# A change to a kernel

A Trainium2 kernel in Tile for eight cores. Each change is traced through the code before it is run; then its result is given, and at the end why.

## The inputs

From the reference program:

~~~python
D_MODEL = 1024
BATCH = 1
SEQ = 256
DEPTH = 2
GRID_W = 64
RET_HEADS = 4
RET_DK = 128
RET_DV = 256
NA_HEADS = 16
NA_DH = 64
NA_WIN_ROWS = 8
NA_WIN_COLS = 16
ML_HEADS = 4
ML_DK = 128
ML_DV = 256
ML_CONV_W = 5
CHUNK = 128
D_FF = -(-8 * D_MODEL // (3 * 256)) * 256
ROPE_BASE = 10000.0
EPS = 1e-6
N_BRANCH = 3
RET_QK = RET_HEADS * RET_DK
RET_V = RET_HEADS * RET_DV
NA_W = NA_HEADS * NA_DH
ML_QK = ML_HEADS * ML_DK
ML_V = ML_HEADS * ML_DV
IN_SPLITS = (RET_QK, RET_QK, RET_V, RET_V, NA_W, NA_W, NA_W, ML_QK, ML_QK, ML_V, ML_V, 4 * ML_HEADS, N_BRANCH * D_MODEL)
IN_W = sum(IN_SPLITS)
kernel_name = "hybrid_retention_natten_mlstm_encoder"
_drawn_inputs = setup_float32
def setup_float32(seed: int = 0) -> dict:
    key = jax.random.key(0)
    ks = jax.random.split(key, 24)
    f32 = jnp.float32
    def nrm(k, shape, scale):
        return jax.random.normal(k, shape, f32) * scale
    x = nrm(ks[0], (BATCH, SEQ, D_MODEL), 1.0)
    norm1_g = 1.0 + nrm(ks[1], (DEPTH, D_MODEL), 0.02)
    w_in = nrm(ks[2], (DEPTH, D_MODEL, IN_W), D_MODEL ** -0.5)
    gate_b = nrm(ks[3], (DEPTH, N_BRANCH * D_MODEL), 0.02)
    ret_base = jnp.log(2.0 ** (5.0 + jnp.arange(RET_HEADS, dtype=f32)) - 1.0)
    ret_decay_logit = ret_base[None, None, :] + nrm(ks[4], (DEPTH, 2, RET_HEADS), 0.1)
    na_rpb = nrm(ks[5], (DEPTH, NA_HEADS, 2 * NA_WIN_ROWS - 1, 2 * NA_WIN_COLS - 1), 0.02)
    ml_conv_w = nrm(ks[6], (DEPTH, ML_CONV_W, 2 * ML_QK), ML_CONV_W ** -0.5)
    ml_conv_b = nrm(ks[7], (DEPTH, 2 * ML_QK), 0.02)
    i_bias = nrm(ks[8], (DEPTH, 2, 1, ML_HEADS), 0.1)
    f_bias = jnp.linspace(3.0, 6.0, ML_HEADS, dtype=f32)[None, None, None, :] + nrm(ks[9], (DEPTH, 2, 1, ML_HEADS), 0.1)
    ml_gate_b = jnp.concatenate([i_bias, f_bias], axis=2)
    ml_norm_g = 1.0 + nrm(ks[10], (DEPTH, ML_V), 0.02)
    w_ret_o = nrm(ks[11], (DEPTH, RET_V, D_MODEL), RET_V ** -0.5)
    w_na_o = nrm(ks[12], (DEPTH, NA_W, D_MODEL), NA_W ** -0.5)
    w_ml_o = nrm(ks[13], (DEPTH, ML_V, D_MODEL), ML_V ** -0.5)
    w_out = nrm(ks[14], (DEPTH, D_MODEL, D_MODEL), D_MODEL ** -0.5)
    norm2_g = 1.0 + nrm(ks[15], (DEPTH, D_MODEL), 0.02)
    w_ffn_up = nrm(ks[16], (DEPTH, D_MODEL, 2 * D_FF), D_MODEL ** -0.5)
    w_ffn_down = nrm(ks[17], (DEPTH, D_FF, D_MODEL), D_FF ** -0.5)
    final_g = 1.0 + nrm(ks[18], (D_MODEL,), 0.02)
    return {"x": x, "norm1_g": norm1_g, "w_in": w_in, "gate_b": gate_b, "ret_decay_logit": ret_decay_logit,
            "na_rpb": na_rpb, "ml_conv_w": ml_conv_w, "ml_conv_b": ml_conv_b, "ml_gate_b": ml_gate_b,
            "ml_norm_g": ml_norm_g, "w_ret_o": w_ret_o, "w_na_o": w_na_o, "w_ml_o": w_ml_o, "w_out": w_out,
            "norm2_g": norm2_g, "w_ffn_up": w_ffn_up, "w_ffn_down": w_ffn_down, "final_g": final_g}
def setup_float32(seed=0):
    import zlib
    import numpy as np
    out = dict(_drawn_inputs(seed))
    spreads = {}
    factors = {'gate_b': 8.0,
     'na_rpb': 35.311,
     'ml_conv_b': 7.303,
     'ml_norm_g': 6.225,
     'norm2_g': 2.674,
     'final_g': 8.469}
    for name, (base, spread) in spreads.items():
        noise = np.random.default_rng([zlib.crc32(name.encode()), seed]).standard_normal(out[name].shape)
        drawn = base * np.exp(spread * noise) if base else spread * noise
        out[name] = __import__('jax').numpy.asarray(drawn.astype(out[name].dtype))
    for name, factor in factors.items():
        out[name] = (out[name] * factor).astype(out[name].dtype)
    return out
def setup_inputs():
    return {k: jnp.asarray(v).astype(jnp.bfloat16) for k, v in setup_float32(0).items()}
~~~

## The kernel

This version passes the check below. Parts that the changes do not touch are left out, as marked.

~~~python
import numpy as np
import ml_dtypes
import concourse.bass as bass
from concourse import mybir
BF = mybir.dt.bfloat16
F32 = mybir.dt.float32
ACT = mybir.ActivationFunctionType
ALU = mybir.AluOpType
AX = mybir.AxisListType
CORES = ("core_a", "core_b", "hbm")
DEPTH, T, D = 2, 256, 1024
FF = 352
EPS = 1e-6
BIG = 1.0e30
NF = 24
def input_shard_spec():
    return {
        "na_rpb": (None, CORES, None, None),
        "w_ret_o": (None, None, CORES),
        "w_na_o": (None, None, CORES),
        "w_ml_o": (None, None, CORES),
        "w_out": (None, None, CORES),
        "w_ffn_down": (None, CORES, None),
        "norm2_g": (None, CORES),
        "final_g": (CORES,),
    }
# ... lines 27 to 74 left out
def kernel(tc, ins, outs):
# ... lines 76 to 83 left out
    def order(later, earlier):
        tc.add_manual_dep(later.ins, earlier.ins.name,
                          mybir.DependencyInfo(mybir.DependencyClass.NoSync, mybir.DependencyReason.DATA), reason="order")
    from contextlib import ExitStack
    with ExitStack() as es:
# ... lines 89 to 93 left out
        s1 = es.enter_context(tc.sbuf_pool(name="work1", bufs=1))
        pm = es.enter_context(tc.psum_pool(name="pm", bufs=4))
        pa = es.enter_context(tc.psum_pool(name="pa", bufs=4))
        def mmt(shape, dt=F32, name="mm"):
            return pm.tile(shape, dt, name=name, tag="mm")
        def att(shape, dt=F32, name="at"):
            return pa.tile(shape, dt, name=name, tag="at")
        IB = cp.tile([128, 128], BF, name="IBT")
        d_id = nc.inline_tensor(np.eye(128, dtype=np.float32).astype(ml_dtypes.bfloat16), name="ident")
        nc.sync.dma_start(out=IB[:], in_=d_id[:, :])
        IB = IB[:]
        XTOK = cp.tile([128, 2, D], BF, name="XTOK")
# ... lines 106 to 108 left out
        VN1 = cp.tile([8, 128], BF, name="VN1")
# ... lines 110 to 113 left out
        PCF = cp.tile([128, NF], F32, name="PCF")
        PCB = cp.tile([128, 2048], BF, name="PCB")
        VR = cp.tile([35, 128], BF, name="VR")
        GBR = cp.tile([128, 48], BF, name="GBR")
# ... lines 118 to 126 left out
        JB, RB = PCB[:, 128:256], PCB[:, 256:384]
        WIN, WNEG = PCB[:, 384:448], PCB[:, 448:512]
        MKF, MKB = PCB[:, 512:640], PCB[:, 640:768]
        CA = PCB[:, 1024:1536].rearrange("p (a t) -> p a t", a=2)
        CS = PCB[:, 1536:2048].rearrange("p (a t) -> p a t", a=2)
        CF = cp.tile([128, 4, 128], F32, name="CF")
        nc.vector.memset(CF[:, 3, :], -1.0)
        IF, NU, NL, NO = (CF[:, i, :] for i in range(4))
        isml, isret, hml, hret = (PCF[:, i:i + 1] for i in range(4))
        hmlq = PCF[:, 16:17]
        ONE = cp.tile([128, 1], BF, name="ONE")
        nc.vector.memset(ONE[:], 1.0)
        LF = cp.tile([128, 2, 4], F32, name="LF")
        nc.vector.memset(LF[:], 0.0)
        FOUR = cp.tile([128, 1], BF, name="FOUR")
        nc.vector.memset(FOUR[:], 4.0)
        ONEF = cp.tile([1, 1], F32, name="ONEF")
        nc.vector.memset(ONEF[:], 1.0)
        NEGC = cp.tile([128, 1], F32, name="NEGC")
        nc.vector.memset(NEGC[:], -3.0e38)
        MH = cp.tile([128, 2], F32, name="MH")
        nc.vector.memset(MH[:], -0.5)
        WZ = cp.tile([128, 512], BF, name="WZ")
        nc.vector.memset(WZ[:], 0.0)
        GFB = cp.tile([128, 128], BF, name="GFB")
        GFF = cp.tile([128, 128], F32, name="GFF")
        PADQ = [ap_.tile([128, 2, T + 4], BF, name=f"PADQ{l}") for l in range(2)]
        for l in range(2):
            nc.vector.memset(PADQ[l][:], 0.0)
        W = []
        pend = []
        def feed(n, after=None):
            for _ in range(n):
                if not pend:
                    return
                for d in pend.pop(0)():
                    if after is not None:
                        tc.add_manual_dep(d.ins, after.ins.name, mybir.DependencyInfo(mybir.DependencyClass.Sync, mybir.DependencyReason.DATA), reason="throttle")
        for l in range(DEPTH):
# ... lines 166 to 168 left out
            def cols(off, n, wl=wl):
                return lambda: wl[:, :, bass.ds(off, n)]
            for name, shape in (("t1", [128, 8, 400]), ("qk", [128, 8, 256]), ("nqk", [128, 8, 256]), ("nb", [128, 2, 6, 64]),
# ... lines 172 to 174 left out
                w[name] = wp.tile(shape, BF, name=f"{name}{l}")
            def add(*parts):
                pend.append(lambda: [nc.sync.dma_start(out=dst, in_=src() if callable(src) else src) for dst, src in parts])
            add((w["t1"][:, :, 384:400], cols(9216, 16)))
            if l == 0:
                feed(1)
                nc.sync.dma_start(out=PCB[:], in_=d_pcb[:, :, :].rearrange("c p f -> p c f")[:, bass.ds(pid, 1), :].rearrange("p c f -> p (c f)"))
                XOT = cp.tile([128, 2, 128], BF, name="XOT")
# ... lines 183 to 209 left out
        EVX = ep.tile([128, 8, T], BF, name="EVX")
        EVX2 = ep.tile([128, 8, T], BF, name="EVX2")
        EVNA = ep.tile([128, 8, T], BF, name="EVNA")
        EVRM = [ep.tile([128, 8, 2, 128], BF, name=f"EVRM{i}") for i in range(2)]
        EVM = [ep.tile([128, 8, 128], BF, name=f"EVM{i}") for i in range(2)]
        EVD = [ep.tile([128, 8, 128], BF, name=f"EVD{i}") for i in range(2)]
        EVS2 = [ep.tile([128, 8], F32, name=f"EVS2{i}") for i in range(2)]
        EVS1 = [ep.tile([128, 8], F32, name=f"EVS1{i}") for i in range(2)]
        XT0 = ep.tile([128, 8, T], BF, name="XT0")
        RSC = ap_.tile([128, 2], F32, name="RSC")
        RSB = ap_.tile([128, T], F32, name="RSB")
        RSH2 = ap_.tile([128, 2], F32, name="RSH2")
        RQ2 = ap_.tile([128, 2], F32, name="RQ2")
        VG1 = cp.tile([128, 8], F32, name="VG1")
        VC = cp.tile([128, 35], F32, name="VC")
        SS = cp.tile([128, 2], F32, name="SS")
        GB4 = cp.tile([128, 2, 2, 2], F32, name="GB4")
        gt = cp.tile([128, 8, 4], F32, name="gt")
        gt2 = cp.tile([128, 4, 4], F32, name="gt2")
        gr2 = cp.tile([128, 4], F32, name="gr2")
        VT = cp.tile([128, 24], F32, name="VT")
        VTB = cp.tile([128, 20], BF, name="VTB")
        VH = cp.tile([128, 10], F32, name="VH")
        xo = ap_.tile([128, T], F32, name="xo")
        EPC = cp.tile([128, 2], F32, name="EPC")
        nc.vector.memset(EPC[:, 0:1], D * EPS / 8)
        nc.vector.memset(EPC[:, 1:2], 4 * D * EPS / 8)
        def rpow(dst, src):
            nc.gpsimd.tensor_tensor(out=dst, in0=src, in1=MH[:, 0:dst.shape[1]], op=ALU.pow)
        def stats_reduce(ev):
            s = sp.tile([128, 1], F32, name="ssum")
            nc.vector.tensor_reduce(out=s[:], in_=ev[:], axis=AX.X, op=ALU.add)
            return s[:]
        def build_dg(l, q, eng):
            if q == 0:
                W[l]["dg"] = wp.tile([128, 10, 128], BF, name=f"DG{l}")
            eng.tensor_tensor(out=W[l]["dg"][:, q * 5:q * 5 + 5, :], in0=IB.unsqueeze(1).to_broadcast([128, 5, 128]),
                              in1=VTB[:, q * 10 + l * 5:q * 10 + l * 5 + 5].unsqueeze(2).to_broadcast([128, 5, 128]), op=ALU.mult)
        def build_nb(l):
            eng = nc.gpsimd
            nbv = W[l]["nb"][:].rearrange("p h r c -> p (h r) c")
            eng.tensor_tensor(out=nbv, in0=nbv, in1=WNEG.unsqueeze(1).to_broadcast([128, 12, 64]), op=ALU.add)
        def build_ng(l):
            nc.gpsimd.tensor_scalar(out=W[l]["ng"][:], in0=W[l]["ng"][:], scalar1=hml, scalar2=None, op0=ALU.mult)
        def build_w4(l):
            W4 = s1.tile([128, 8, 4], BF, name="W4")
            w4t = s1.tile([128, 8, 4, 4], BF, name="w4t")
            nc.vector.tensor_tensor(out=w4t[:], in0=W[l]["t1"][:, :, 384:400].rearrange("p k (a h) -> p k a h", h=4),
                                    in1=PCF[:, 8:12].unsqueeze(1).unsqueeze(1).to_broadcast([128, 8, 4, 4]), op=ALU.mult)
            with nc.allow_low_precision("one-hot select"):
                nc.vector.tensor_reduce(out=W4[:], in_=w4t[:], axis=AX.X, op=ALU.add)
            W[l]["w4"] = W4
        def warm(n):
            ps = att([128, 512], F32, "warm")
            for _ in range(n):
                nc.tensor.matmul(ps[:], WZ[:, 0:128], WZ[:], start=True, stop=True)
        def table(name, after=None):
            pre = nc.scalar.preload_act_table_set(name)
            if after is not None:
                order(pre, after)
            return pre
# ... lines 271 to 273 left out
        junk = s1.tile([128, D], BF, name="junk", tag="P4")
# ... lines 275 to 302 left out
        nc.vector.tensor_tensor(out=g41, in0=g41, in1=gr2[:].unsqueeze(2), op=ALU.add)
        def setup_conv():
            vps = att([128, 24], BF, "vps")
            nc.tensor.transpose(vps[:], VR[0:24, :], IB[0:24, 0:24])
            nc.vector.tensor_scalar(out=VT[:], in0=vps[:], scalar1=isml, scalar2=None, op0=ALU.mult)
            ctr = VT[:, 0:20].rearrange("p (a k) -> p a k", k=5)[:, :, 2:3]
            nc.vector.tensor_scalar(out=ctr, in0=ctr, scalar1=isret, scalar2=None, op0=ALU.add)
            nc.vector.tensor_copy(VTB[:], VT[:, 0:20])
            build_dg(0, 0, nc.vector)
            build_dg(0, 1, nc.gpsimd)
            nc.vector.tensor_scalar(out=VH[:, 0:4], in0=VT[:, 20:24], scalar1=0.5, scalar2=None, op0=ALU.mult)
        def setup_rest():
            vps = att([128, 35], BF, "vps")
            nc.tensor.transpose(vps[:], VR[:], IB[0:35, 0:35])
            nc.vector.tensor_scalar(out=VH[:, 4:10], in0=vps[:, 24:30], scalar1=0.5, scalar2=None, op0=ALU.mult)
            nc.vector.tensor_scalar(out=VC[:, 30:35], in0=vps[:, 30:35], scalar1=32.0, scalar2=None, op0=ALU.mult)
            xps = att([128, T], BF, "xps")
            for b in range(2):
                nc.tensor.transpose(xps[:, b * 128:(b + 1) * 128], XOT[:, b, :], IB)
            nc.scalar.copy(xo[:], xps[:])
        last_act = None
        outs_sh = [EVNA[:], EVX2[:], EVX[:]] + [t[:] for t in EVRM + EVM + EVD + EVS2 + EVS1]
        with tc.collective(replica_groups=[list(range(8))], shared_outs=outs_sh, sems=30) as cc:
            for l in range(DEPTH):
                w = W[l]
                last = l == DEPTH - 1
                XT = EVX if last else XT0
                sem = list(cc.sems)[l * 15:l * 15 + 15]
                def bcast(dst, src, si, pat="R p f -> S p R f", kind="repeat"):
                    inc = cc.remote_dma_broadcast_einops(dst, src, remote_sem=sem[si], **{kind: pat})
                    cc.wait_inc(sem[si], inc, acquire=[dst])
                RSH = s1.tile([128, 2], F32, name="RSH")
                RSR = s1.tile([128, 2], F32, name="RSR")
                VN = s1.tile([128, 2, 384], BF, name="VN")
                G4 = s1.tile([128, 2, 4], F32, name="G4")
                nab = s1.tile([128, 2, 2], F32, name="nab")
                lg = s1.tile([128, 2, 2], F32, name="lg")
                MB_ = s1.tile([128, 2, T], F32, name="MB_")
                AC_ = s1.tile([128, 2, 2], F32, name="AC_")
                ARD = s1.tile([128, 4, 128], F32, name="ARD")
                WW = s1.tile([128, 6, 128], BF, name="WW")
                BC_ = s1.tile([128, 2, 2], F32, name="BC_")
                EM = s1.tile([128, 2, 2], F32, name="EM")
                U1 = s1.tile([128, 2, T], BF, name="U1")
                TH = s1.tile([128, 2, T], BF, name="TH")
                QK = s1.tile([128, 2, T], BF, name="QK")
                M2 = s1.tile([128, 2, T], BF, name="M2")
                NQK = s1.tile([128, 3, T], BF, name="NQK")
                RSBM = s1.tile([128, 2, T], F32, name="RSBM")
                P4 = s1.tile([128, 2, 2, T], BF, name="P4", tag="P4")
                SM = s1.tile([128, 2, 2], F32, name="SM")
                MXN = s1.tile([128, 2, 2], F32, name="MXN")
                RI = s1.tile([128, 2, 2], F32, name="RI")
                PT = s1.tile([128, 2, 2, T], BF, name="PT")
                YNA = s1.tile([128, T], BF, name="YNA")
                GS = s1.tile([128, 2, T], BF, name="GS")
                SW = s1.tile([128, 6, 128], BF, name="SW")
                DN = s1.tile([128, 4], F32, name="DN")
                mv = s1.tile([128, 2, 2], F32, name="mv")
                rv = s1.tile([128, 2], F32, name="rv")
                THM = s1.tile([128, 3, T], BF, name="THM")
                QKP = PADQ[l]
                P = {}
                def proj_t(wt, c0, ps):
                    for k in range(8):
                        nc.tensor.matmul(ps, wt[:, k, c0:c0 + 128], XT[:, k, :], start=(k == 0), stop=(k == 7))
                def gates(b):
                    if b == 0:
                        P["gp"] = att([128, 2, 4], F32, "gp")
                    for k in range(8):
                        nc.tensor.matmul(P["gp"][:, b, :], XT[:, k, b * 128:(b + 1) * 128], w["w4"][:, k, :],
                                         start=(k == 0), stop=(k == 7))
                def t1(b, k0=0, k1=8):
                    if k0 == 0:
                        P["t1", b] = mmt([128, 384], F32, "t1")
                    ps = P["t1", b]
                    for k in range(k0, k1):
                        nc.tensor.matmul(ps[:], XT[:, k, b * 128:(b + 1) * 128], w["t1"][:, k, 0:384],
                                         start=(k == 0), stop=(k == 7))
                def vn(b):
                    if b:
                        nc.scalar.mul(VN[:, b, :], P["t1", b][:], RSC[:, b:b + 1])
                    else:
                        nc.vector.tensor_scalar(out=VN[:, b, :], in0=P["t1", b][:], scalar1=RSC[:, b:b + 1], scalar2=None, op0=ALU.mult)
                def stats(b):
                    rpow(RSC[:, b:b + 1], stats_reduce(EVS1[b]))
                def rsb_mm():
                    ps = P["rsb"] = att([128, T], F32, "rsps")
                    for b in range(2):
                        nc.tensor.matmul(ps[:, b * 128:(b + 1) * 128], RSC[:, b:b + 1].to_broadcast([128, 128]), IF, start=True, stop=True)
                def rsb_ev():
                    nc.vector.tensor_copy(RSB[:], P["rsb"][:])
                def small():
                    nc.gpsimd.tensor_scalar(out=RSH[:], in0=RSC[:], scalar1=0.5, scalar2=None, op0=ALU.mult)
                    nc.gpsimd.tensor_scalar(out=RSR[:], in0=RSC[:], scalar1=hret, scalar2=None, op0=ALU.mult)
                def g4(b):
                    nc.vector.scalar_tensor_tensor(out=G4[:, b, :], in0=P["gp"][:, b, :], scalar=RSC[:, b:b + 1],
                                                   in1=GB4[:, l].rearrange("p a b -> p (a b)"), op0=ALU.mult, op1=ALU.add)
                def lf():
                    xg = G4[:].rearrange("p b (d t) -> p b d t", t=2)[:, :, :, 1]
                    nc.vector.scalar_tensor_tensor(out=nab[:], in0=xg, scalar=-1.0, in1=xg, op0=ALU.mult, op1=ALU.min)
                    nc.scalar.activation(lg[:], nab[:], ACT.Exp)
                    e2 = nc.scalar.activation(lg[:], lg[:], ACT.Ln, bias=1.0)
                    table("exp_and_others", e2)
                    nc.vector.scalar_tensor_tensor(out=LF[:, :, 0:2].rearrange("p d b -> p b d"), in0=xg, scalar=0.0, in1=lg[:], op0=ALU.min, op1=ALU.subtract)
                def qk(i):
                    if i == 0:
                        P["qk"] = mmt([128, 2, T], F32, "qk")
                    proj_t(w["qk"], i * 128, P["qk"][:, i, :])
                def qkp():
                    nc.vector.tensor_tensor(out=QKP[:, :, 2:2 + T], in0=P["qk"][:], in1=RSB[:].unsqueeze(1).to_broadcast([128, 2, T]), op=ALU.mult)
                def arow():
                    bcp = att([128, 2, 2], F32, "bcp")
                    bcf = bcp[:].rearrange("p a b -> p (a b)")
                    lff = LF[:].rearrange("p a b -> p (a b)")
                    nc.tensor.matmul(bcf, NU, lff[:, 0:4], start=True, stop=False)
                    nc.tensor.matmul(bcf[:, 2:4], NL, lff[:, 4:6], start=False, stop=False)
                    nc.tensor.matmul(bcf[:, 1:3], NO, lff[:, 0:6:5], start=False, stop=True)
                    nc.vector.tensor_tensor(out=AC_[:], in0=bcp[:], in1=G4[:].rearrange("p b (d t) -> p t d b", t=2)[:, 0], op=ALU.add)
                def arow2():
                    ps = P["arow"] = att([128, 2, T], F32, "arow")
                    for d in range(2):
                        for b in range(2):
                            nc.tensor.matmul(ps[:, d, b * 128:(b + 1) * 128], AC_[:, d, b:b + 1].to_broadcast([128, 128]), IF, start=True, stop=True)
                def scan(d):
                    if d == 0:
                        nc.vector.tensor_tensor_scan(out=MB_[:, 0, :], data0=NEGC[:].to_broadcast([128, T]), data1=P["arow"][:, 0, :], initial=-3.0e38, op0=ALU.max, op1=ALU.max)
                    else:
                        P["scan"] = nc.vector.tensor_tensor_scan(out=MB_[:, 1, ::-1], data0=NEGC[:].to_broadcast([128, T]), data1=P["arow"][:, 1, ::-1], initial=-3.0e38, op0=ALU.max, op1=ALU.max)
                def ard():
                    nc.scalar.activation(WW[:, 4, :], MB_[:, 0, 128:256], ACT.Exp, bias=AC_[:, 0, 0:1], scale=-1.0)
                    nc.scalar.activation(WW[:, 5, :], MB_[:, 1, 0:128], ACT.Exp, bias=AC_[:, 1, 1:2], scale=-1.0)
                    for d in range(2):
                        for b in range(2):
                            nc.vector.scalar_tensor_tensor(out=ARD[:, d * 2 + b, :], in0=MB_[:, d, b * 128:(b + 1) * 128],
                                                           scalar=AC_[:, d, b:b + 1], in1=MKF if d == 0 else MKB, op0=ALU.subtract, op1=ALU.max)
                def wwx():
                    nc.scalar.activation(WW[:, 0:4, :], ARD[:], ACT.Exp, scale=-1.0)
                def mcp():
                    ps = P["mcp"] = att([128, 2, 2], F32, "mcp")
                    for d in range(2):
                        for b in range(2):
                            nc.tensor.matmul(ps[:, d, b:b + 1], MB_[0:1, d, b * 128:(b + 1) * 128], ONEF[:], start=True, stop=True)
                def emx():
                    nc.vector.tensor_tensor(out=BC_[:], in0=AC_[:], in1=G4[:].rearrange("p b (d t) -> p t d b", t=2)[:, 0], op=ALU.subtract)
                    nc.vector.tensor_tensor(out=BC_[:], in0=BC_[:], in1=P["mcp"][:], op=ALU.subtract)
                    nc.scalar.activation(EM[:], BC_[:], ACT.Exp)
                def conv():
                    u1 = P["u1"] = mmt([128, 2, T], F32, "u1")
                    for i in range(2):
                        for k in range(5):
                            nc.tensor.matmul(u1[:, i, :], w["dg"][:, i * 5 + k, :], QKP[:, i, k:k + T], start=(k == 0), stop=(k == 4))
                    u2 = P["u2"] = mmt([128, 2, T], F32, "u2")
                    nc.tensor.matmul(u2[:], RB, QKP[:, :, 2:2 + T], start=True, stop=True)
                def th():
                    for i in range(2):
                        ci = l * 2 + i
                        nc.scalar.activation(TH[:, i, :], P["u1"][:, i, :], ACT.Tanh, bias=VH[:, ci:ci + 1], scale=0.5)
                    for i in range(2):
                        ci = l * 2 + i
                        nc.scalar.activation(U1[:, i, :], P["u1"][:, i, :], ACT.Identity, bias=VT[:, 20 + ci:21 + ci])
                def qkx():
                    nc.vector.tensor_tensor(out=M2[:], in0=P["u2"][:], in1=CS, op=ALU.mult)
                    for i in range(2):
                        nc.vector.scalar_tensor_tensor(out=TH[:, i, :], in0=TH[:, i, :], scalar=hmlq if i == 0 else hml, in1=CA[:, i, :], op0=ALU.mult, op1=ALU.add)
                    nc.vector.tensor_tensor(out=TH[:], in0=TH[:], in1=U1[:], op=ALU.mult)
                    nc.vector.tensor_tensor(out=QK[:], in0=TH[:], in1=M2[:], op=ALU.add)
                def stm():
                    st = P["st"] = att([128, 2, T], F32, "st")
                    for jb in range(2):
                        nc.tensor.matmul(st[:, jb, :], QK[:, 1, jb * 128:(jb + 1) * 128], QK[:, 0, :], start=True, stop=True)
                def nqk():
                    ps = P["nqk"] = mmt([128, 2, T], F32, "nqk")
                    for i in range(2):
                        proj_t(w["nqk"], i * 128, ps[:, i, :])
                def rsbm():
                    for h in range(2):
                        nc.scalar.mul(RSBM[:, h, :], P["rsb"][:], PCF[:, 17 + h:18 + h])
                def nqke():
                    nc.vector.tensor_tensor(out=NQK[:, 0:2, :], in0=P["nqk"][:, 0, :].unsqueeze(1).to_broadcast([128, 2, T]), in1=RSBM[:], op=ALU.mult)
                    nc.vector.tensor_tensor(out=NQK[:, 2, :], in0=P["nqk"][:, 1, :], in1=RSB[:], op=ALU.mult)
                def score(h):
                    ps = P["S", h] = att([128, 2, T], F32, "S")
                    for qb in range(2):
                        nc.tensor.matmul(ps[:, qb, :], NQK[:, h, qb * 128:(qb + 1) * 128], NQK[:, 2, :], start=True, stop=False)
                        nc.tensor.matmul(ps[:, qb, :], JB, w["nb"][:, h, 2 - 2 * qb:6 - 2 * qb, :].rearrange("p r c -> p (r c)"),
                                         start=False, stop=True)
                def smax(h):
                    ps = P["S", h]
                    P["mx"] = nc.vector.tensor_reduce(out=MXN[:, h, :], in_=ps[:], axis=AX.X, op=ALU.max, negate=True)
                    for qb in range(2):
                        nc.scalar.activation(P4[:, h, qb, :], ps[:, qb, :], ACT.Exp, bias=MXN[:, h, qb:qb + 1],
                                             accum_out=SM[:, h, qb:qb + 1])
                def sdiv(h):
                    nc.vector.reciprocal(RI[:, h, :], SM[:, h, :])
                    for qb in range(2):
                        nc.vector.tensor_scalar(out=P4[:, h, qb, :], in0=P4[:, h, qb, :], scalar1=RI[:, h, qb:qb + 1],
                                                scalar2=None, op0=ALU.mult)
                def ptr(h):
                    pt = att([128, 2, T], BF, "pt")
                    for kb in range(2):
                        for qb in range(2):
                            nc.tensor.transpose(pt[:, kb, qb * 128:(qb + 1) * 128], P4[:, h, qb, kb * 128:(kb + 1) * 128], IB)
                    if h:
                        nc.vector.tensor_copy(PT[:, h], pt[:])
                    else:
                        nc.scalar.copy(PT[:, h], pt[:])
                def pvm(h):
                    if h == 0:
                        P["pv"] = att([128, T], F32, "pv")
                    for kb in range(2):
                        nc.tensor.matmul(P["pv"][h * 64:(h + 1) * 64, :], VN[:, kb, 256 + h * 64:256 + (h + 1) * 64],
                                         PT[:, h, kb, :], start=(kb == 0), stop=(kb == 1))
                def yna_c():
                    P["yna"] = nc.scalar.copy(YNA[:], P["pv"][:])
                def yna_b():
                    bcast(EVNA[:], YNA[:], 0)
                def gproj(b):
                    ps = P["g", b] = mmt([128, T], F32, "gp")
                    for k in range(8):
                        nc.tensor.matmul(ps[:], XT[:, k, b * 128:(b + 1) * 128], w["g"][:, k, :], start=(k == 0), stop=(k == 7))
                def gate(b):
                    ps = P["g", b]
                    tg = sp.tile([128, T], BF, name="tg")
                    nc.scalar.activation(tg[:], ps[:], ACT.Tanh, scale=RSH[:, b:b + 1])
                    gg = sp.tile([128, T], BF, name="gg")
                    nc.vector.scalar_tensor_tensor(out=gg[:], in0=ps[:], scalar=RSR[:, b:b + 1], in1=w["ng"][:], op0=ALU.mult, op1=ALU.add)
                    nc.vector.scalar_tensor_tensor(out=GS[:, b, :], in0=tg[:], scalar=1.0, in1=gg[:], op0=ALU.add, op1=ALU.mult)
                def swx():
                    st = P["st"]
                    std = bass.AP(st[:].tensor, st[:].offset, [list(st[:].ap[0]), [384, 2], [1, 128]])
                    nc.vector.tensor_tensor(out=SW[:, 4:6, :], in0=st[:].rearrange("p a (b c) -> p (a b) c", c=128)[:, 1:3, :], in1=WW[:, 4:6, :], op=ALU.mult)
                    for d in range(2):
                        nc.vector.tensor_tensor(out=SW[:, d * 2:d * 2 + 2, :], in0=std, in1=WW[:, d * 2:d * 2 + 2, :], op=ALU.mult)
                TERMS = {(0, 0): [(0, 0)], (0, 1): [(0, 4), (1, 1)], (1, 0): [(0, 2), (1, 5)], (1, 1): [(1, 3)]}
                def denm():
                    den = P["den"] = att([128, 4], F32, "den")
                    for ib in range(2):
                        for d in range(2):
                            tt = TERMS[(d, ib)]
                            for n_, (jb, o) in enumerate(tt):
                                nc.tensor.matmul(den[:, d * 2 + ib:d * 2 + ib + 1], SW[:, o, :], ONE[:], start=(n_ == 0), stop=(n_ == len(tt) - 1))
                def numm(ib):
                    nm = P["num", ib] = mmt([128, 2, T], F32, "num")
                    for d in range(2):
                        tt = TERMS[(d, ib)]
                        for n_, (jb, o) in enumerate(tt):
                            nc.tensor.matmul(nm[:, d, :], SW[:, o, :], VN[:, jb, 0:256], start=(n_ == 0), stop=(n_ == len(tt) - 1))
                def dnx():
                    den = P["den"]
                    nc.vector.scalar_tensor_tensor(out=DN[:], in0=den[:], scalar=-1.0, in1=EM[:].rearrange("p a b -> p (a b)"), op0=ALU.mult, op1=ALU.max)
                    nc.vector.tensor_tensor(out=DN[:], in0=den[:], in1=DN[:], op=ALU.max)
                    nc.vector.reciprocal(DN[:], DN[:])
                    nc.vector.tensor_scalar(out=DN[:], in0=DN[:], scalar1=isml, scalar2=isret, op0=ALU.mult, op1=ALU.add)
                def hha(ib):
                    hh = P["hh", ib] = sp.tile([128, T], F32, name="hh")
                    nc.scalar.mul(hh[:], P["num", ib][:, 0, :], DN[:, ib:ib + 1])
                def hhx(ib):
                    nm, hh = P["num", ib], P["hh", ib]
                    nc.vector.scalar_tensor_tensor(out=hh[:], in0=nm[:, 1, :], scalar=DN[:, 2 + ib:3 + ib], in1=hh[:],
                                                   op0=ALU.mult, op1=ALU.add)
                    bs = sp.tile([128, 6], F32, name="bs")
                    nc.vector.bn_stats(out=bs[:], in_=hh[:])
                    nc.vector.bn_aggr(out=mv[:, ib, :], in_=bs[:])
                def rvx(ib):
                    nc.gpsimd.tensor_scalar(out=rv[:, ib:ib + 1], in0=mv[:, ib, 1:2], scalar1=EPS, scalar2=None, op0=ALU.add)
                    nc.gpsimd.tensor_tensor(out=rv[:, ib:ib + 1], in0=rv[:, ib:ib + 1], in1=MH[:, 0:1], op=ALU.pow)
                    dg = P["dgr", ib] = sp.tile([128, 128], BF, name="dgr")
                    nc.gpsimd.tensor_scalar(out=dg[:], in0=IB, scalar1=rv[:, ib:ib + 1], scalar2=None, op0=ALU.mult)
                def lnx(ib):
                    hn = P["hn", ib] = sp.tile([128, T], BF, name="hn")
                    nc.vector.scalar_tensor_tensor(out=hn[:], in0=P["hh", ib][:], scalar=mv[:, ib, 0:1], in1=GS[:, ib, :], op0=ALU.subtract, op1=ALU.mult)
                def lny(ib):
                    yp = att([128, 2, 128], F32, "yp")
                    for s in range(2):
                        nc.tensor.matmul(yp[:, s, :], P["hn", ib][:].rearrange("p (c s) -> p s c", s=2)[:, s, :], P["dgr", ib][:], start=True, stop=True)
                    YT = sp.tile([128, 2, 128], BF, name="YT")
                    P["yt"] = nc.scalar.copy(YT[:], yp[:])
                    bcast(EVRM[ib][:].rearrange("p r s t -> p r (s t)"), YT[:].rearrange("p s t -> p (s t)"), 1 + ib)
                def mixm(b):
                    ps = P["mix", b] = mmt([128, T], F32, "mix")
                    proj_t(w["mix"], b * 128, ps[:])
                def mixe(b):
                    ms = sp.tile([128, T], BF, name="ms")
                    nc.vector.tensor_tensor(out=ms[:], in0=P["mix", b][:], in1=RSB[:], op=ALU.mult)
                    ci = 4 + l * 3 + b
                    nc.scalar.activation(THM[:, b, :], ms[:], ACT.Tanh, bias=VH[:, ci:ci + 1], scale=0.5)
                if not last:
                    gates(0)
                    gates(1)
                    nc.gpsimd.tensor_copy(CF[:, 1:3, :], PCB[:, 768:1024].rearrange("p (a b) -> p a b", a=2))
                    rsb_mm()
                    g4(0)
                    g4(1)
                    lf()
                    rsb_ev()
                    small()
                    gq.dma_start(out=VR[24:30, :], in_=ins["gate_b"].rearrange("l (b c) -> (l b) c", b=3)[:, bass.ds(pid * 128, 128)])
                    gq.dma_start(out=VR[30:32, :], in_=ins["norm1_g"][:, bass.ds(pid * 128, 128)])
                    gq.dma_start(out=VR[32:34, :], in_=ins["norm2_g"][:, :])
                    gq.dma_start(out=VR[34:35, :], in_=ins["final_g"].rearrange("(a c) -> a c", a=1))
                    gq.dma_start(out=GFB[:], in_=ins["final_g"][:].partition_broadcast(128))
                    warm(3)
                    arow()
                    qk(0)
                    setup_conv()
                    arow2()
                    rsbm()
                    qk(1)
                else:
                    table("natural_log_exp_and_others", last_act)
                    stats(0)
                    gates(0)
                    g4(0)
                    stats(1)
                    gates(1)
                    qk(0)
                    g4(1)
                    lf()
                    rsb_mm()
                    rsb_ev()
                    small()
                    arow()
                    qk(1)
                    rsbm()
                    qkp()
                    arow2()
                scan(0)
                scan(1)
                if last:
                    feed(10, P["scan"])
                else:
                    qkp()
                conv()
                mcp()
                ard()
                nqk()
                build_nb(l)
                build_ng(l)
                if last:
                    nc.gpsimd.tensor_scalar(out=GFF[:], in0=GFB[:], scalar1=32.0, scalar2=None, op0=ALU.mult)
                th()
                wwx()
                qkx()
                nqke()
                emx()
                t1(0, 0, 3)
                stm()
                t1(0, 3, 6)
                score(0)
                score(1)
                t1(0, 6, 8)
                t1(1)
                swx()
                smax(0)
                smax(1)
                vn(0)
                vn(1)
                sdiv(0)
                denm()
                numm(0)
                numm(1)
                dnx()
                sdiv(1)
                hha(0)
                hha(1)
                ptr(0)
                hhx(0)
                ptr(1)
                hhx(1)
                gproj(0)
                pvm(0)
                pvm(1)
                yna_c()
                yna_b()
                rvx(0)
                rvx(1)
                if not last:
                    setup_rest()
                if not last:
                    feed(2, P["yna"])
                gproj(1)
                gate(0)
                lnx(0)
                mixm(0)
                gate(1)
                lny(0)
                lnx(1)
                mixm(1)
                lny(1)
                mixm(2)
                if not last:
                    feed(2, P["yt"])
                mixe(0)
# ... lines 697 to 704 left out
                for hf in range(2):
# ... lines 706 to 711 left out
                    zz = sp.tile([128, 3, 128], BF, name="zz")
                    nc.vector.scalar_tensor_tensor(out=zz[:], in0=THM[:, :, hf * 128:(hf + 1) * 128], scalar=1.0, in1=z[:], op0=ALU.add, op1=ALU.mult)
                    mg = sp.tile([128, 128], BF, name="mg")
                    nc.vector.tensor_tensor(out=mg[:], in0=zz[:, 0, :], in1=zz[:, 1, :], op=ALU.add)
                    mgi = nc.vector.tensor_tensor(out=mg[:], in0=mg[:], in1=zz[:, 2, :], op=ALU.add)
                    bcast(EVM[hf][:], mg[:], 3 + hf)
                warm(7)
                def push_q(hf):
                    tsl = slice(hf * 128, hf * 128 + 128)
                    sq = P["sq", hf] = sp.tile([128, 128], BF, name="sq")
                    nc.scalar.activation(sq[:], xo[:, tsl], ACT.Square)
                def push_s(hf, dsts, ssi, ec):
                    sq = P["sq", hf]
                    sps = att([128, 1], F32, "sps")
                    nc.tensor.matmul(sps[:], sq[:], (FOUR if ec else ONE)[:], start=True, stop=True)
                    sv = sp.tile([128, 1], F32, name="sv")
                    nc.scalar.activation(sv[:], sps[:], ACT.Identity, bias=EPC[:, ec:ec + 1])
                    bcast(dsts[:].unsqueeze(2), sv[:], ssi)
                def push_x(hf, gcol, dst, si):
                    tsl = slice(hf * 128, hf * 128 + 128)
                    xg_ = sp.tile([128, 128], BF, name="xgm")
                    P["xg"] = nc.vector.tensor_scalar(out=xg_[:], in0=xo[:, tsl], scalar1=gcol, scalar2=None, op0=ALU.mult)
                    bcast(dst, xg_[:], si)
                    push_q(hf)
# ... lines 736 to 746 left out
                A = {}
                def fstats(hf):
                    rpow(RSH2[:, hf:hf + 1], stats_reduce(EVS2[hf]))
                    nc.gpsimd.tensor_tensor(out=RQ2[:, hf:hf + 1], in0=RSH2[:, hf:hf + 1], in1=RSH2[:, hf:hf + 1], op=ALU.mult)
                def fup(hf, au):
                    ps = A[hf, au] = mmt([128, FF], F32, "up")
                    for k in range(8):
                        nc.tensor.matmul(ps[:], EVX2[:, k, hf * 128:(hf + 1) * 128], w["up"][:, k, au * FF:(au + 1) * FF], start=(k == 0), stop=(k == 7))
                def fa(hf):
                    ta = A[hf, "ta"] = sp.tile([128, FF], BF, name="ta")
                    ti = nc.scalar.activation(ta[:], A[hf, 0][:], ACT.Tanh, scale=RSH2[:, hf:hf + 1])
                    nc.vector.scalar_tensor_tensor(out=ta[:], in0=ta[:], scalar=1.0, in1=A[hf, 0][:], op0=ALU.add, op1=ALU.mult)
                    return ti
                def fu(hf):
                    ac = A[hf, "ac"] = sp.tile([128, FF], BF, name="ac")
                    nc.vector.scalar_tensor_tensor(out=ac[:], in0=A[hf, 1][:], scalar=RQ2[:, hf:hf + 1], in1=A[hf, "ta"][:], op0=ALU.mult, op1=ALU.mult)
                def ft(hf):
                    ac = A[hf, "ac"]
                    at3 = att([128, 3, 128], BF, "at3")
                    for m in range(3):
                        n = 128 if m < 2 else 96
                        nc.tensor.transpose(at3[0:n, m, :], ac[:, m * 128:m * 128 + n], IB)
                    act = A[hf, "act"] = sp.tile([128, 3, 128], BF, name="act")
                    nc.vector.tensor_copy(act[:, 0:2, :], at3[:, 0:2, :])
                    nc.scalar.copy(act[0:96, 2, :], at3[0:96, 2, :])
                def fdown(hf, s4):
                    act = A[hf, "act"]
                    if s4 == 0:
                        A[hf, "DM"] = sp.tile([128, 8, 128], BF, name="DM")
                    DM = A[hf, "DM"]
# ... lines 777 to 790 left out
                fu(0)
                if not last:
                    build_dg(1, 0, nc.gpsimd)
                fstats(1)
                if not last:
                    build_dg(1, 1, nc.gpsimd)
                    build_w4(1)
                fup(1, 0)
# ... lines 799 to 808 left out
                if last:
                    xkp = att([128, 2, 128], F32, "xkp")
                    for hf in range(2):
                        nc.tensor.matmul(xkp[:, hf, :], xo[:, hf * 128:(hf + 1) * 128], IF, start=True, stop=True)
                    XOK = s1.tile([128, 2, 128], F32, name="XOK")
                    nc.scalar.copy(XOK[:], xkp[:])
                else:
                    warm(4)
                for hf in range(2):
                    tsl = slice(hf * 128, hf * 128 + 128)
                    ps = mmt([128, 128], F32, "xs")
                    if not last:
                        for r in range(8):
                            nc.tensor.matmul(ps[:], EVD[hf][:, r, :], IB, start=(r == 0), stop=(r == 7))
                        nc.vector.scalar_tensor_tensor(out=xo[:, tsl], in0=ps[:], scalar=2.0, in1=xo[:, tsl], op0=ALU.mult, op1=ALU.add)
                        push_x(hf, VC[:, 31:32], EVX[:, :, tsl], 11 + hf)
                        push_s(hf, EVS1[hf], 13 + hf, 0)
                        warm(3 + 2 * hf)
                    else:
                        for r in range(8):
                            nc.tensor.matmul(ps[:], IB, EVD[hf][:, r, :], start=(r == 0), stop=(r == 7))
                        xk = sp.tile([128, 128], F32, name="xk")
                        nc.vector.scalar_tensor_tensor(out=xk[:], in0=ps[:], scalar=2.0, in1=XOK[:, hf, :], op0=ALU.mult, op1=ALU.add)
                        sqk = sp.tile([128, 128], BF, name="sqk")
                        sv = sp.tile([128, 1], F32, name="sv")
                        nc.scalar.activation(sqk[:], xk[:], ACT.Square, accum_out=sv[:])
                        xt = sp.tile([128, 128], BF, name="xt")
                        nc.vector.tensor_tensor(out=xt[:], in0=xk[:], in1=GFF[:], op=ALU.mult)
                        nc.vector.tensor_scalar(out=sv[:], in0=sv[:], scalar1=EPC[:, 0:1], scalar2=None, op0=ALU.add)
                        bcast(EVS1[hf][:].unsqueeze(2), sv[:], 13 + hf)
                        bcast(EVX[:, :, tsl], xt[:], 11 + hf)
                if not last:
                    feed(5, P["xg"])
                else:
                    for hf in range(2):
                        rpow(RSC[:, hf:hf + 1], stats_reduce(EVS1[hf]))
                    for hf in range(2):
                        ob = sp.tile([128, D], BF, name="ob")
                        nc.vector.tensor_scalar(out=ob[:].rearrange("p (r c) -> p r c", r=8), in0=EVX[:, :, hf * 128:(hf + 1) * 128], scalar1=RSC[:, hf:hf + 1], scalar2=None, op0=ALU.mult)
                        nc.sync.dma_start(out=out[0, hf * 128:(hf + 1) * 128, :], in_=ob[:])
~~~

## The check

Each version is built for the chip and then run in the instruction-level simulator with its race detector on. The run must end, and the outputs must be finite and agree with the reference within bounds. A version can fail by a data race, a semaphore race, a deadlock, NaN or inf, wrong values, a read of memory that it has not written, or a refusal by the build. The simulator fills memory that was never written with NaN and refuses most reads of bytes that still belong to an earlier tile. Tile gives a tile its slot at its first write; tiles of one tag take their slots in the order in which the code first writes them, while other ready work may be reordered; a deadlock over slots is found when the kernel is built.

## Change 1, to the kernel above

~~~diff
--- before.py
+++ after.py
@@ -353,7 +353,6 @@
                 SM = s1.tile([128, 2, 2], F32, name="SM")
                 MXN = s1.tile([128, 2, 2], F32, name="MXN")
                 RI = s1.tile([128, 2, 2], F32, name="RI")
-                PT = s1.tile([128, 2, 2, T], BF, name="PT")
                 YNA = s1.tile([128, T], BF, name="YNA")
                 GS = s1.tile([128, 2, T], BF, name="GS")
                 SW = s1.tile([128, 6, 128], BF, name="SW")
@@ -380,10 +379,7 @@
                         nc.tensor.matmul(ps[:], XT[:, k, b * 128:(b + 1) * 128], w["t1"][:, k, 0:384],
                                          start=(k == 0), stop=(k == 7))
                 def vn(b):
-                    if b:
-                        nc.scalar.mul(VN[:, b, :], P["t1", b][:], RSC[:, b:b + 1])
-                    else:
-                        nc.vector.tensor_scalar(out=VN[:, b, :], in0=P["t1", b][:], scalar1=RSC[:, b:b + 1], scalar2=None, op0=ALU.mult)
+                    nc.vector.tensor_scalar(out=VN[:, b, :], in0=P["t1", b][:], scalar1=RSC[:, b:b + 1], scalar2=None, op0=ALU.mult)
                 def stats(b):
                     rpow(RSC[:, b:b + 1], stats_reduce(EVS1[b]))
                 def rsb_mm():
@@ -439,13 +435,14 @@
                 def wwx():
                     nc.scalar.activation(WW[:, 0:4, :], ARD[:], ACT.Exp, scale=-1.0)
                 def mcp():
-                    ps = P["mcp"] = att([128, 2, 2], F32, "mcp")
-                    for d in range(2):
-                        for b in range(2):
-                            nc.tensor.matmul(ps[:, d, b:b + 1], MB_[0:1, d, b * 128:(b + 1) * 128], ONEF[:], start=True, stop=True)
+                    dgm = s1.tile([128, 4, 128], F32, name="dgm", tag="PTD")
+                    nc.gpsimd.tensor_tensor(out=dgm[:], in0=MB_[:].rearrange("p d (b i) -> p (d b) i", i=128),
+                                            in1=IF.unsqueeze(1).to_broadcast([128, 4, 128]), op=ALU.mult)
+                    P['dgm'] = dgm
                 def emx():
-                    nc.vector.tensor_tensor(out=BC_[:], in0=AC_[:], in1=G4[:].rearrange("p b (d t) -> p t d b", t=2)[:, 0], op=ALU.subtract)
-                    nc.vector.tensor_tensor(out=BC_[:], in0=BC_[:], in1=P["mcp"][:], op=ALU.subtract)
+                    nc.vector.tensor_reduce(out=BC_[:].rearrange("p d b -> p (d b)"), in_=P['dgm'][:], axis=AX.X, op=ALU.add)
+                    nc.gpsimd.tensor_tensor(out=BC_[:], in0=AC_[:], in1=BC_[:], op=ALU.subtract)
+                    nc.gpsimd.tensor_tensor(out=BC_[:], in0=BC_[:], in1=G4[:].rearrange("p b (d t) -> p t d b", t=2)[:, 0], op=ALU.subtract)
                     nc.scalar.activation(EM[:], BC_[:], ACT.Exp)
                 def conv():
                     u1 = P["u1"] = mmt([128, 2, T], F32, "u1")
@@ -499,20 +496,22 @@
                         nc.vector.tensor_scalar(out=P4[:, h, qb, :], in0=P4[:, h, qb, :], scalar1=RI[:, h, qb:qb + 1],
                                                 scalar2=None, op0=ALU.mult)
                 def ptr(h):
-                    pt = att([128, 2, T], BF, "pt")
+                    if h == 0:
+                        P["PT"] = s1.tile([128, 2, 2, T], BF, name="PT", tag="PTD")
+                    pt = P["pt", h] = att([128, 2, T], BF, "pt")
                     for kb in range(2):
                         for qb in range(2):
                             nc.tensor.transpose(pt[:, kb, qb * 128:(qb + 1) * 128], P4[:, h, qb, kb * 128:(kb + 1) * 128], IB)
-                    if h:
-                        nc.vector.tensor_copy(PT[:, h], pt[:])
-                    else:
-                        nc.scalar.copy(PT[:, h], pt[:])
+                    if h == 0:
+                        nc.scalar.copy(P["PT"][:, h], pt[:])
+                def ptc(h):
+                    nc.vector.tensor_copy(P["PT"][:, h], P["pt", h][:])
                 def pvm(h):
                     if h == 0:
                         P["pv"] = att([128, T], F32, "pv")
                     for kb in range(2):
                         nc.tensor.matmul(P["pv"][h * 64:(h + 1) * 64, :], VN[:, kb, 256 + h * 64:256 + (h + 1) * 64],
-                                         PT[:, h, kb, :], start=(kb == 0), stop=(kb == 1))
+                                         P["PT"][:, h, kb, :], start=(kb == 0), stop=(kb == 1))
                 def yna_c():
                     P["yna"] = nc.scalar.copy(YNA[:], P["pv"][:])
                 def yna_b():
@@ -527,7 +526,9 @@
                     nc.scalar.activation(tg[:], ps[:], ACT.Tanh, scale=RSH[:, b:b + 1])
                     gg = sp.tile([128, T], BF, name="gg")
                     nc.vector.scalar_tensor_tensor(out=gg[:], in0=ps[:], scalar=RSR[:, b:b + 1], in1=w["ng"][:], op0=ALU.mult, op1=ALU.add)
-                    nc.vector.scalar_tensor_tensor(out=GS[:, b, :], in0=tg[:], scalar=1.0, in1=gg[:], op0=ALU.add, op1=ALU.mult)
+                    P["tg", b], P["gg", b] = tg, gg
+                def gsx(b):
+                    nc.vector.scalar_tensor_tensor(out=GS[:, b, :], in0=P["tg", b][:], scalar=1.0, in1=P["gg", b][:], op0=ALU.add, op1=ALU.mult)
                 def swx():
                     st = P["st"]
                     std = bass.AP(st[:].tensor, st[:].offset, [list(st[:].ap[0]), [384, 2], [1, 128]])
@@ -591,6 +592,7 @@
                     gates(0)
                     gates(1)
                     nc.gpsimd.tensor_copy(CF[:, 1:3, :], PCB[:, 768:1024].rearrange("p (a b) -> p a b", a=2))
+                    setup_conv()
                     rsb_mm()
                     g4(0)
                     g4(1)
@@ -605,14 +607,15 @@
                     warm(3)
                     arow()
                     qk(0)
-                    setup_conv()
+                    qk(1)
+                    rsbm()
+                    qkp()
                     arow2()
-                    rsbm()
-                    qk(1)
                 else:
                     table("natural_log_exp_and_others", last_act)
                     stats(0)
                     gates(0)
+                    warm(2)
                     g4(0)
                     stats(1)
                     gates(1)
@@ -631,13 +634,11 @@
                 scan(1)
                 if last:
                     feed(10, P["scan"])
-                else:
-                    qkp()
                 conv()
-                mcp()
                 ard()
                 nqk()
                 build_nb(l)
+                mcp()
                 build_ng(l)
                 if last:
                     nc.gpsimd.tensor_scalar(out=GFF[:], in0=GFB[:], scalar1=32.0, scalar2=None, op0=ALU.mult)
@@ -651,41 +652,43 @@
                 t1(0, 3, 6)
                 score(0)
                 score(1)
+                denm()
                 t1(0, 6, 8)
                 t1(1)
                 swx()
                 smax(0)
                 smax(1)
+                dnx()
                 vn(0)
+                sdiv(0)
                 vn(1)
-                sdiv(0)
-                denm()
+                gproj(0)
                 numm(0)
                 numm(1)
-                dnx()
                 sdiv(1)
+                gate(0)
+                gsx(0)
                 hha(0)
                 hha(1)
                 ptr(0)
+                ptr(1)
                 hhx(0)
-                ptr(1)
+                rvx(0)
+                ptc(1)
                 hhx(1)
-                gproj(0)
                 pvm(0)
                 pvm(1)
+                gproj(1)
                 yna_c()
                 yna_b()
-                rvx(0)
                 rvx(1)
                 if not last:
                     setup_rest()
-                if not last:
                     feed(2, P["yna"])
-                gproj(1)
-                gate(0)
                 lnx(0)
+                gate(1)
+                gsx(1)
                 mixm(0)
-                gate(1)
                 lny(0)
                 lnx(1)
                 mixm(1)
@@ -823,7 +826,7 @@
                         nc.vector.scalar_tensor_tensor(out=xo[:, tsl], in0=ps[:], scalar=2.0, in1=xo[:, tsl], op0=ALU.mult, op1=ALU.add)
                         push_x(hf, VC[:, 31:32], EVX[:, :, tsl], 11 + hf)
                         push_s(hf, EVS1[hf], 13 + hf, 0)
-                        warm(3 + 2 * hf)
+                        warm(3 + hf)
                     else:
                         for r in range(8):
                             nc.tensor.matmul(ps[:], IB, EVD[hf][:, r, :], start=(r == 0), stop=(r == 7))
~~~

### Trace

1. The diff, hunk by hunk.
 - The per-layer `PT` tile goes away.
 - `vn(b)` becomes VectorE `tensor_scalar` for both blocks (PSUM `t1` into `VN`).
 - `mcp` drops its PSUM tile and four matmuls; it writes `dgm` [128,4,128] F32 in tag `PTD` on GpSimd. `emx` reduces `dgm` into `BC_`, then subtracts twice on GpSimd.
 - `ptr` allocates `P["PT"]` in tag `PTD`; `ptc(1)` takes over the second PSUM copy; `pvm` reads `P["PT"]`.
 - `gate` leaves `tg` and `gg` in `P`; `gsx` writes `GS`.
 - Layer 0: `setup_conv` moves up before `rsb_mm`; `qk(1)`, `rsbm`, `qkp` go before `arow2`. Last layer: `warm(2)` is added.
 - `mcp` moves after `build_nb`.
 - `denm()` moves to just after `score(1)`; `dnx`, `gproj`, `gate`, `gsx`, `rvx`, `ptc` are moved.
 - One later `warm` count changes from `3 + 2 * hf` to `3 + hf`.

2. `vn`. Input `P["t1", b][:]` is PSUM F32, scalar `RSC[:, b:b + 1]` is SBUF F32, output `VN` is SBUF. The Trainium skill allows VectorE one tensor input from PSUM, and pointer scalars do not count. Legal. `t1(1)` precedes `vn(1)` in the new order, so both PSUM tiles are complete.

3. `mcp`/`emx`. Do the new values equal the old? The old matmul took row 0 of `MB_` to a column: entry p is `MB_[0, d, b*128+p]`. The new product keeps `MB_[p, d, b*128+p]` and the sum returns that. `MB_` comes from `arow`, whose left operand is `AC_` broadcast to 128 columns, so every partition holds the same row and the two agree. Index 0..3 is (d,b) in both: `"p d (b i) -> p (d b) i"` against `BC_` as `"p d b -> p (d b)"`. Then AC − MB − G4 equals the old AC − G4 − MB up to rounding. All GpSimd operands (`MB_`, `IF`, `dgm`, `AC_`, `G4`, `BC_`) are SBUF. The step closes on values and on legality.

4. Tag `PTD`. `dgm` is 4·128·4 = 2048 bytes per partition; `PT` is 2·2·256·2 = 2048 bytes. One slot, as pool `s1` has `bufs=1`. First writes in order: `dgm` of layer 0 in `mcp`, `PT` of layer 0 in `ptr(0)`, then the same in layer 1. Does `PT` wait on something that waits on it? `dgm`'s last reader is the reduce in `emx`, before any `ptr`; `PT`'s last reader is `pvm(1)`, before layer 1's `mcp`. No cycle. The net `s1` space is unchanged, since `PT` had 2048 bytes before.

5. `setup_conv` early in layer 0. It reads `VR[0:24, :]`, `isml`, `isret` and `IB`. The loads of `VR` rows 0 to 23 are in lines left out; the rows that the printed `gq.dma_start` lines write are 24 to 34, which only `setup_rest` reads. `build_dg(0, ...)` still precedes `conv`. The writes of `VT` precede `th`. No reversed order is visible here.

6. `qkp` and `rsbm` in layer 0. `qkp` reads `P["qk"]`, complete after `qk(1)`, and `RSB`, written by `rsb_ev` above. `rsbm` reads `P["rsb"]`, written by `rsb_mm`. Producer lines come first in each case.

7. `denm`. What does it read? `nc.tensor.matmul(den[:, d * 2 + ib:d * 2 + ib + 1], SW[:, o, :], ONE[:], ...)`. Who writes `SW`? Only `swx`: `SW[:, 4:6, :]` and, per d, `SW[:, d * 2:d * 2 + 2, :]`. The new sequence is
 `score(0)`, `score(1)`, `denm()`, `t1(0, 6, 8)`, `t1(1)`, `swx()`.
 So in the code's order the read comes before the write. Before the change the order was `swx()` ... `denm()`.

8. Run of `denm` in layer 0. First trip ib=0, d=0: term (0,0), so `SW[:, 0, :]`. Next ib=0, d=1: terms (0,2) and (1,5). Then ib=1, d=0: (0,4) and (1,1). Last ib=1, d=1: (1,3). All six blocks are read. `SW = s1.tile([128, 6, 128], BF, name="SW")` is made anew in each layer, so layer 0's tile has had no write when these six matmuls are issued. Could tracking put them after `swx`? Tile follows accesses in the order in which the code makes them: the read has no earlier writer to depend on, and the later write in `swx` becomes a write after a read. The dependency therefore runs the wrong way, and no line restores the order.

9. What do those bytes hold? A tile gets its slot at its first write; at `denm` the tile `SW` has none. The matmuls name either an unplaced tile or bytes never filled. No initial memset of `SW` is printed. If the access ran, the bytes would be NaN, `den` would be NaN, and `dnx` would read it. The illegal read comes before any such result. In layer 1 the new `SW` object repeats the fault, with the slot having last held layer 0's tile.

10. PSUM slots around the move. Tag `at` has four: `st`, `S0`, `S1`, `den` fill it. `st` is freed by `swx`, `S` by `smax`, `den` by `dnx`, all before `ptr(0)` asks for `pt`. Tag `mm`: `u1`, `u2`, `nqk`, `t1(0)`, then `t1(1)`, `g0`, `num0`, `num1` reuse them in turn; `num1` takes `t1(0)`'s slot, freed by `vn(0)`, and `g1` takes `t1(1)`'s, freed by `vn(1)`. No wait on a later line appears.

11. Remaining moves. `dnx` reads `EM`, written in `emx`, earlier. `gate(0)` follows `gproj(0)`, `gsx(0)` follows `gate(0)`, and both `GS` halves precede their `lnx`. `ptc(1)` follows `ptr(1)` and precedes `pvm(1)`. `rvx(0)` follows `hhx(0)`. `warm` writes a PSUM tile that nobody reads, so its counts change no value. The buffer count of pool `sp` is left out, so the longer lives of `tg` and `gg` are not judged.

12. Weighing. The rearranged copies, the diagonal extraction and the shared `PTD` slot hold together. The one fault is certain on every schedule: `denm()` consumes `SW` before `swx()` has written it, in layer 0 already. It should surface as a read of an unwritten tile. A refusal by the build on the unplaced tile, or NaN later on, are the lesser possibilities.

Verdict before the run: it reads memory that it has not written, or goes out of bounds (chance of passing: 3 in 100).

### Result

The version read memory that it had not written, or went out of bounds.

~~~text
concourse.bass_interp.WorkerFailure: Worker process crashed during simulation: 1 (exit code 1), 2 (exit code 1), 3 (exit code 1), 4 (exit code 1), 5 (exit code 1), 6 (exit code 1), 7 (exit code 1), 8 (exit code 1)
Worker 1 raised RuntimeError: Attempt to read data for sbuf tensor SW_340 (id: 109) accessed memory that's uninitialized
(The other workers' errors are in this exception's `raised`, and on stderr.)
~~~

## Trying a fix

Steps 7 to 9 found this fault: `SW_340` is the `SW` that `denm()` reads before `swx()`; the message prints worker 1's error, and all eight crashed. The repair must put the reader after its only writer and before `dnx()`, so directly after `swx()`.

~~~diff
--- before.py
+++ after.py
@@ -653,8 +653,8 @@
                 score(0)
                 score(1)
-                denm()
                 t1(0, 6, 8)
                 t1(1)
                 swx()
+                denm()
                 smax(0)
                 smax(1)
~~~

All six blocks of `SW` are written before the matmuls read them, and `den` is complete before `dnx()`. In tag `at`, `den` still follows `st`, `S0` and `S1`, so it fills the fourth slot and its order there is unchanged. The remaining risk is a fault that the crash hid, such as the left-out buffer count of `sp` or the `VR` loads behind the early `setup_conv()`; neither looks likely. Chance of passing: 88 in 100.

The patched version passed the check.

The pass confirms that `denm()` after `swx()` mends this fault; the patched version was not run on a chip. The patch cures it and gives up issuing the six matmuls ahead of `t1(0, 6, 8)`. Between `smax(1)` and `dnx()` would also be after the writes. The forecast's "neither looks likely" was a guess at left-out lines. No run tested the other hunks alone.

## Why change 1 failed

The rule comes from the code with Tile's tracking: dependencies follow the traced order, so a read with no earlier writer waits for no write of that tile, and a later write can only be ordered after it. Before the change `swx()` stood in front of `denm()`, and that order alone protected the read.

On a chip (not run) the matmuls would multiply whatever SBUF held, giving wrong denominators to `dnx()`, so the harm is real.

The trace in hindsight. The forecast was right, and steps 7 to 9 decided it. Recounted, `TERMS` holds 1 + 2 + 2 + 1 = 6 entries, and `dgm` and `PT` are 2048 bytes each, as stated.

Step 11 is wrong that `tg` and `gg` live longer: `gsx(0)` stands directly after `gate(0)` and `gsx(1)` directly after `gate(1)`, so the last read of both tiles follows the same instructions as before, and the left-out buffer count of `sp` matters to them no more than it did. Step 5 rested on left-out lines, the loads of `VR` rows 0 to 23. The patched version keeps the early `setup_conv()`, so its pass settles that doubt for the simulator.

To carry over. When a change moves calls of helper functions past one another in a Tile kernel, list for each moved call the tiles it reads and confirm that every call that writes the bytes it needs still stands earlier in the code.
